# A change to a kernel

A Trainium2 kernel in Tile. Each change is traced through the code before it is run; then its result is given, and at the end why.

## The inputs

From the reference program:

~~~python
D_MODEL = 1024
BATCH = 1
SEQ = 256
DEPTH = 2
N_MIXERS = 2
HEAD_DIM = 64
FOX_HEADS = D_MODEL // HEAD_DIM
DIL_HEADS = D_MODEL // HEAD_DIM
DIL_CONFIGS = ((128, 1), (512, 4), (2048, 16))
N_DIL_GROUPS = len(DIL_CONFIGS)
ROPE_THETA = 500000.0
ROPE_DIM = HEAD_DIM // 4
D_FF = 2816
Q_BLOCK = 128
EPS = 1e-6
MACARON_WEIGHT = 0.5
N_SUBLAYERS = 3
N_FOX_LAYERS = (DEPTH + 1) // 2
N_DIL_LAYERS = DEPTH // 2
FOX_IN = 3 * FOX_HEADS * HEAD_DIM + FOX_HEADS
DIL_IN = N_DIL_GROUPS * 3 * DIL_HEADS * HEAD_DIM
kernel_name = "hybrid_fox_dilated_macaron_adaln"
_drawn_inputs = setup_inputs
def setup_inputs(seed: int = 0) -> dict:
    key = jax.random.key(seed)
    ks = jax.random.split(key, 20)
    D = D_MODEL
    nrm = jax.random.normal
    x = nrm(ks[0], (BATCH, SEQ, D), jnp.float32)
    c = nrm(ks[1], (BATCH, D), jnp.float32)
    offs = jax.random.randint(ks[2], (BATCH, 1), 0, 4096, dtype=jnp.int32)
    positions = (offs + jnp.arange(SEQ, dtype=jnp.int32)[None, :]).astype(jnp.int32)
    mod_w = nrm(ks[3], (DEPTH, D, N_SUBLAYERS * 3 * D), jnp.float32) * (0.5 * D ** -0.5)
    mod_b = nrm(ks[4], (DEPTH, N_SUBLAYERS * 3 * D), jnp.float32) * 0.01
    norm_g = 1.0 + 0.02 * nrm(ks[5], (DEPTH, N_SUBLAYERS, D), jnp.float32)
    ffn_w_gate = nrm(ks[6], (DEPTH, 2, D, D_FF), jnp.float32) * D ** -0.5
    ffn_w_up = nrm(ks[7], (DEPTH, 2, D, D_FF), jnp.float32) * D ** -0.5
    ffn_w_down = nrm(ks[8], (DEPTH, 2, D_FF, D), jnp.float32) * D_FF ** -0.5
    fox_w_in = nrm(ks[9], (N_FOX_LAYERS, D, FOX_IN), jnp.float32) * D ** -0.5
    fox_b_f = jax.random.uniform(ks[10], (N_FOX_LAYERS, FOX_HEADS), jnp.float32, 1.0, 6.0)
    fox_q_g = 1.0 + 0.02 * nrm(ks[11], (N_FOX_LAYERS, HEAD_DIM), jnp.float32)
    fox_k_g = 1.0 + 0.02 * nrm(ks[12], (N_FOX_LAYERS, HEAD_DIM), jnp.float32)
    fox_w_out = nrm(ks[13], (N_FOX_LAYERS, FOX_HEADS * HEAD_DIM, D), jnp.float32) * (FOX_HEADS * HEAD_DIM) ** -0.5
    dil_w_in = nrm(ks[14], (N_DIL_LAYERS, D, DIL_IN), jnp.float32) * D ** -0.5
    dil_q_g = 1.0 + 0.02 * nrm(ks[15], (N_DIL_LAYERS, N_DIL_GROUPS, HEAD_DIM), jnp.float32)
    dil_k_g = 1.0 + 0.02 * nrm(ks[16], (N_DIL_LAYERS, N_DIL_GROUPS, HEAD_DIM), jnp.float32)
    dil_w_out = nrm(ks[17], (N_DIL_LAYERS, DIL_HEADS * HEAD_DIM, D), jnp.float32) * (DIL_HEADS * HEAD_DIM) ** -0.5
    return {"x": x, "c": c, "positions": positions, "mod_w": mod_w, "mod_b": mod_b,
            "norm_g": norm_g, "ffn_w_gate": ffn_w_gate, "ffn_w_up": ffn_w_up,
            "ffn_w_down": ffn_w_down, "fox_w_in": fox_w_in, "fox_b_f": fox_b_f,
            "fox_q_g": fox_q_g, "fox_k_g": fox_k_g, "fox_w_out": fox_w_out,
            "dil_w_in": dil_w_in, "dil_q_g": dil_q_g, "dil_k_g": dil_k_g, "dil_w_out": dil_w_out}
def setup_inputs(seed=0):
    import zlib
    import numpy as np
    out = dict(_drawn_inputs(seed))
    spreads = {}
    factors = {'mod_b': 5.295,
     'norm_g': 8.0,
     'fox_q_g': 8.0,
     'fox_k_g': 8.0,
     'dil_q_g': 8.0,
     'dil_k_g': 8.0}
    for name, (base, spread) in spreads.items():
        noise = np.random.default_rng([zlib.crc32(name.encode()), seed]).standard_normal(out[name].shape)
        drawn = base * np.exp(spread * noise) if base else spread * noise
        out[name] = __import__('jax').numpy.asarray(drawn.astype(out[name].dtype))
    for name, factor in factors.items():
        out[name] = (out[name] * factor).astype(out[name].dtype)
    return out
~~~

## The kernel

This version passes the check below. Parts that the changes do not touch are left out, as marked.

~~~python
import heapq
from collections import deque
from contextlib import ExitStack
import concourse.bass as bass
import concourse.tile as tile
from concourse import mybir
from concourse._compat import with_exitstack
F32 = mybir.dt.float32
F32R = mybir.dt.float32r
I32 = mybir.dt.int32
BF16 = mybir.dt.bfloat16
AF = mybir.ActivationFunctionType
OP = mybir.AluOpType
AX = mybir.AxisListType
P = 128
D = 1024
S = 256
NT = S // P
KT = D // P
DFF = 2816
NF = DFF // P
H = 16
HD = 64
HG = 4
ROPE = 8
lo8, hi8 = slice(0, ROPE), slice(ROPE, 2 * ROPE)
OPEN_PE = 0
OPEN_GROUPS = (2, 2, 2, 2)
OPEN_HEAD = 4
OPEN_HOLD = 2
LO_BUFS = 2
T_FOX = 3
T_DIL = 3
PV_FOX = 2
PV_DIL = 2
FOX_FIRST = (6, 7, 7, 7)
FOX_PV = (0, 0, 14, 0)
CUM_DELAY = 8
FOX_ORDER = (("v", 0), ("qk", 0), ("qk", 1), ("v", 1), ("qk", 2), ("qk", 3), ("v", 2), ("v", 3))
DIL_FIRST = 8
DIL_PV = 14
WBUFS = 7
LAG = 4
FIRST = 4
TURN1 = 3
PUMP_FFN = 50
PUMP_FOX = 32
PUMP_DIL = 70
MOD_DELAY = 4
ACT_DELAY = 3
NORM_FOX = 5
NORM_DIL = 6
RAWS = 4
AHEAD = 6
MAN = 0
RI_DELAY = 1
SLACK = 50000.0
AT_LEAST = 2
BEHIND = 2
SLIP = 1000.0
REL = 1
QUIET0 = 5
QUIET1 = 0
QUIETM = 8
HEAD_GAP = 2
MODS_A = ((0, 0, 2), (0, 1, 0), (0, 1, 1))
MODS_FOX = ((0, 1, 2), (0, 2, 0), (0, 2, 1))
MODS_B = ((0, 2, 2), (1, 0, 0), (1, 0, 1))
MODS_B2 = ((1, 0, 2), (1, 1, 0), (1, 1, 1))
MODS_DIL = ((1, 1, 2), (1, 2, 0), (1, 2, 1))
MODS_C = ((1, 2, 2),)
NG = H // HG
CUM = P
GW = HG * HD
DIL = ((128, 1), (512, 4), (2048, 16))
ND = len(DIL)
EPS = 1e-6
NEG = -1.0e30
BIG = 3.0e38
MAGIC = 12582912.0
INV_FREQ = ("0x1.0000000000000p+0", "0x1.8d275e0000000p-3", "0x1.3411900000000p-5", "0x1.ddee9c0000000p-8",
            "0x1.72ba440000000p-10", "0x1.1f91f00000000p-12", "0x1.be21880000000p-15", "0x1.5a0f4e0000000p-17")
INV_2PI = (0.1591796875, -2.4743378162384033e-05, -1.0300027497578412e-09)
TWO_PI = 6.283185307179586
PI_IN = 3.1415925
@with_exitstack
def trunk_kernel(ctx, tc, x_in, c_in, positions, mod_w, mod_b, norm_g, w_gate, w_up, w_down,
                 fox_w_in, fox_b_f, fox_q_g, fox_k_g, fox_w_out,
                 dil_w_in, dil_q_g, dil_k_g, dil_w_out, out, n_sub=6):
    nc = tc.nc
    const = ctx.enter_context(tc.tile_pool(name="const", bufs=1))
    main = ctx.enter_context(tc.tile_pool(name="main", bufs=1))
    rawp = ctx.enter_context(tc.tile_pool(name="raw", bufs=1))
    wp = ctx.enter_context(tc.tile_pool(name="wp", bufs=WBUFS))
    dp = ctx.enter_context(tc.tile_pool(name="dp", bufs=1, space=bass.MemoryType.DRAM))
    ps = ctx.enter_context(tc.tile_pool(name="ps", bufs=1, space=bass.MemoryType.PSUM))
    engines = mybir.EngineType
    ctx.enter_context(tc.manual_schedule(engines={engines.PE, engines.SP}))
    def in_order(on=True):
        return tc.manual_schedule(engines={engines.DVE, engines.Activation, engines.Pool}) if on else ExitStack()
    clock = {"pe": 0.0, "dve": 0.0, "act": 0.0}
    def size(ap):
        n = 1
        for d in ap.shape[1:]:
            n *= d
        return n
    def pe_cost(name, out, ins):
        if name == "transpose":
            return size(out) * 0.86
        return size(out) / 2.4 * (4 if ins[0].dtype == F32 else 1) + 5
    class Timed:
        def __init__(self, key, engine, cost):
            self.key, self.engine, self.cost = key, engine, cost
        def __getattr__(self, name):
            fn = getattr(self.engine, name)
            def run(*args, **kw):
                out = args[0] if args else kw["out"]
                if self.key != "pe":
                    clock[self.key] = max(clock[self.key], clock["pe"] - SLIP)
                clock[self.key] += self.cost(name, out, args[1:])
                return fn(*args, **kw)
            return run
    pe = Timed("pe", nc.tensor, pe_cost)
    dve = Timed("dve", nc.vector, lambda name, out, ins: size(out) * 1.045 + 65)
    act = Timed("act", nc.scalar, lambda name, out, ins: size(out) * 0.92 + 30)
    def late(key):
        return clock[key] > clock["pe"] + SLACK
    def bank():
        return ps.tile([P, 512], F32, tag="bank", bufs=8, name="bank")
    def bank4():
        return ps.tile([P, 4, P], F32, tag="bank", bufs=8, name="bank4")
    now = [0]
    events = []
    def at(delay, fn, mod=False):
        heapq.heappush(events, (now[0] + delay, seq(), fn, mod))
    seq_n = [0]
    def seq():
        seq_n[0] += 1
        return seq_n[0]
    def tick():
        now[0] += 1
        weights.advance()
        while events and events[0][0] <= now[0]:
            heapq.heappop(events)[2]()
    def spread_out(delay, steps):
        def run():
            try:
                next(steps)
                at(2, run)
            except StopIteration:
                pass
        at(delay, run)
    def dram(t, off, ap):
        return bass.AP(tensor=t.tensor, offset=t.offset + off, ap=ap)
    ident = const.tile([P, P], F32, name="ident")
# ... lines 156 to 158 left out
    ones = const.tile([P, P], F32R, name="ones")
    nc.gpsimd.memset(ones.bitcast(F32), 1.0)
    mhalf = const.tile([P, 8], F32, name="mhalf")
    nc.gpsimd.memset(mhalf, -0.5)
    x = []
    for t in range(NT):
        x.append(main.tile([P, D], F32, tag=f"x{t}", name=f"x{t}"))
    hTh = [main.tile([P, KT, P], F32R, name=f"hTh{t}") for t in range(NT)]
    hTl = [main.tile([P, KT, P], F32R, name=f"hTl{t}") for t in range(NT)]
    ccols = const.tile([P, 1, KT], F32, name="ccols")
    gbcol = const.tile([P, 3, KT], F32, name="gbcol")
    ccol, (g00, shift_b, scale_b) = ccols[:, 0, :], (gbcol[:, i, :] for i in range(3))
    quiet = [0, 0]
    class Weights:
        def __init__(self):
            self.plan, self.raws, self.parts, self.stamps = [], [], [], []
            self.loaded = self.hi = self.lo = self.used = self.live = 0
            self.started = False
        def load(self):
            if self.loaded < len(self.plan):
                shape, loads = self.plan[self.loaded]
                raw = rawp.tile([P] + shape, F32, tag="raw", bufs=RAWS, name="raw")
                for view, src in loads(raw):
                    nc.sync.dma_start(view, src)
                self.raws.append(raw)
                self.loaded += 1
        def start(self):
            self.started = True
            for _ in range(RAWS):
                self.load()
        def split_hi(self):
            shape = self.plan[self.hi][0]
            wh = wp.tile([P] + shape, F32R, tag="wh", name="wh")
            wl = wp.tile([P] + shape, F32R, tag="wl", name="wl")
            act.copy(wh, self.raws[self.hi])
            self.parts.append((wh, wl))
            self.stamps.append(now[0])
            self.hi += 1
            self.live += 1
        def split_lo(self):
            wh, wl = self.parts[self.lo]
            dve.tensor_sub(wl, self.raws[self.lo], wh.bitcast(F32))
            self.lo += 1
            self.load()
        def advance(self):
            if self.started and now[0] >= quiet[0]:
                if self.lo < self.hi and self.stamps[self.lo] < now[0] and (
                        self.lo < self.used + AT_LEAST or not late("dve")):
                    self.split_lo()
                if self.hi < min(self.used + AHEAD, self.loaded) and self.live < WBUFS and (
                        self.hi < self.used + AT_LEAST + 1 or not late("act")):
                    self.split_hi()
        def need(self):
            self.used += 1
            while self.lo < self.used:
                if self.hi == self.lo:
                    self.split_hi()
                self.split_lo()
            return self.parts[self.used - 1]
        def release(self):
            def run():
                self.live -= 1
            at(REL, run)
    weights = Weights()
    mods = {}
    class Mods:
        def __init__(self, order):
            self.steps = [(v, k) for v in order for k in range(KT)]
            self.loaded, self.done, self.open = 0, 0, 0
            self.raws, self.biases, self.dst = deque(), deque(), {}
        def start(self):
            z = main.tile([P, D], F32, name="bias")
            nc.gpsimd.memset(z, 0.0)
            self.bias_tile = z
            self.bias(0)
            self.load()
            self.load()
        def bias(self, step):
            if step < len(self.steps):
                l, s, j = self.steps[step][0]
                col = (s * 3 + j) * D
                nc.sync.dma_start(self.bias_tile[0:1, :], mod_b[l:l + 1, col:col + D])
        def load(self):
            if self.loaded < len(self.steps):
                (l, s, j), k = self.steps[self.loaded]
                col = (s * 3 + j) * D
                raw = rawp.tile([P, D], F32, tag="mraw", bufs=2, name="mraw")
                nc.sync.dma_start(raw, mod_w[l, k * P:(k + 1) * P, col:col + D])
                self.raws.append(raw)
                self.loaded += 1
        def run(self):
            v, k = self.steps[self.done]
            l, s, j = v
            if k == 0:
                assert not self.open
                self.open += 1
                self.acc = main.tile([P, D], F32, tag="acc", bufs=1, name="acc")
            acc, raw = self.acc, self.raws.popleft()
            dve.scalar_tensor_tensor(acc, raw, ccol[:, k:k + 1], self.bias_tile if k == 0 else acc,
                                           op0=OP.mult, op1=OP.add)
            self.done += 1
            self.load()
            if k == 0:
                self.bias(self.done - 1 + KT)
            elif k == 2:
                dst = main.tile([P, D], F32, tag=f"mod{j}", name=f"mod{j}")
# ... lines 265 to 269 left out
        def finish(self, v, acc):
            def hi():
                if weights.live >= WBUFS:
                    return at(1, hi)
                ah = wp.tile([P, D], F32R, tag="wh", name="wh")
                al = wp.tile([P, D], F32R, tag="wl", name="wl")
                weights.live += 1
                act.copy(ah, acc)
                at(1, lambda: lo(ah, al))
            def lo(ah, al):
                dve.tensor_sub(al, acc, ah.bitcast(F32))
                for h in range(2):
                    sl = slice(h * 512, (h + 1) * 512)
                    at(MOD_DELAY, lambda sl=sl, h=h: spread(sl, ah[:, sl], al[:, sl], h))
            def spread(sl, ah, al, h):
# ... lines 285 to 288 left out
                if v[2] == 1:
                    dve.scalar_tensor_tensor(dst[:, sl], bp, 1.0, dst[:, sl], op0=OP.add, op1=OP.mult)
                elif v[2] == 2 and v[1] != 1:
                    act.activation(dst[:, sl], bp, AF.Copy, scale=0.5)
# ... lines 293 to 299 left out
        def __init__(self, vectors, units):
            self.n, self.units, self.done, self.seen = len(vectors) * KT, units, 0, 0
        def __call__(self):
            self.seen += 1
            self.go(min(self.n, -(-self.n * self.seen // self.units)))
        def go(self, want, force=False):
            if self.done < want and now[0] >= quiet[1] and (
                    force or self.done < want - BEHIND or not late("dve")):
                if vectors.open and vectors.steps[vectors.done][1] == 0:
                    return
                vectors.run()
                self.done += 1
        def flush(self):
            while self.done < self.n or vectors.open:
                self.go(self.n, True)
                tick()
    vectors = Mods(MODS_A + MODS_FOX + MODS_B + MODS_B2 + MODS_DIL + MODS_C)
    def mm3(o, ah, al, wh, wl, first, last):
        pe.matmul(o, ah, wh, start=first, stop=False)
        pe.matmul(o, ah, wl, start=False, stop=False)
        pe.matmul(o, al, wh, start=False, stop=last)
    def square(t, h, ss):
        junk = main.tile([P, 512], BF16, tag="junk", bufs=2, name="junk")
        act.activation(junk, x[t][:, h * 512:(h + 1) * 512], AF.Square, scale=1.0 / 32.0,
                             accum_out=ss[:, h:h + 1])
    def rms_scale(ss):
        ms = main.tile([P, 1], F32, tag="msq", bufs=4, name="msq")
        dve.scalar_tensor_tensor(ms, ss[:, 0:1], EPS, ss[:, 1:2], op0=OP.add, op1=OP.add)
        rs = main.tile([P, 1], F32, tag="rs", bufs=4, name="rs")
        nc.gpsimd.tensor_tensor(rs, ms, mhalf[:, 0:1], op=OP.pow)
        return rs
    class Boundary:
        def __init__(self, t, ys, l, s):
            self.t, self.ys, self.gate = t, ys, mods[l, s, 2]
            self.next = (l, s + 1) if s < 2 else (l + 1, 0)
            self.last = self.next[0] * 3 + self.next[1] >= n_sub
            self.ss = main.tile([P, 2], F32, tag="ss", bufs=4, name="ss")
            self.g, self.u = {}, {}
        def half(self, h):
            return slice(h * 512, (h + 1) * 512)
        def gated(self, h):
            self.g[h] = main.tile([P, 512], F32, tag="gy", bufs=2, name="gy")
            dve.tensor_mul(self.g[h], self.ys[h], self.gate[:, self.half(h)])
        def add(self, h):
            t, sl = self.t, self.half(h)
            dve.tensor_add(x[t][:, sl], x[t][:, sl], self.g[h])
            if self.last:
                dst = out[0].rearrange("(j r) d -> r j d", r=NT)[t] if n_sub > 3 else out[0, t * P:(t + 1) * P, :]
                nc.sync.dma_start(dst[:, sl], x[t][:, sl])
            else:
                square(t, h, self.ss)
        def gain(self, h):
            if not self.last:
                self.u[h] = main.tile([P, 512], F32, tag="u", bufs=3, name="u")
                dve.tensor_mul(self.u[h], x[self.t][:, self.half(h)], mods[self.next + (1,)][:, self.half(h)])
        def root(self):
            if not self.last:
                self.rs = rms_scale(self.ss)
        def scale(self, h):
            if not self.last:
                dve.scalar_tensor_tensor(self.u[h], self.u[h], self.rs, mods[self.next + (0,)][:, self.half(h)],
                                               op0=OP.mult, op1=OP.add)
        def turn(self, h, low=True):
            if self.last:
                return
            t, tp, ks = self.t, bank4(), slice(h * 4, (h + 1) * 4)
            for k in range(4):
                pe.transpose(tp[:, k, :], self.u[h][:, k * P:(k + 1) * P], ident)
            act.copy(hTh[t][:, ks, :], tp)
            self.low = lambda: dve.tensor_sub(hTl[t][:, ks, :], tp, hTh[t][:, ks, :].bitcast(F32))
            if low:
                self.low()
    def two_tiles(n, n_first, products, pump):
        ready = []
        def run(i, t):
            products(i, ready[i], t)
            tick()
        def both(i):
            run(i, 1)
            weights.release()
# ... lines 380 to 388 left out
    def plan_out(n_k, src):
        for k in range(n_k):
            weights.plan.append(([D], lambda raw, k=k: [(raw, src[k * P:(k + 1) * P, :])]))
    def out_phase(n_k, ah, al, l, s, pump, ready=None):
        ys = [[bank() for _ in range(2)] for _ in range(NT)]
        def products(k, w, t, halves=(0, 1)):
            while ready is not None and (k, t) not in ready:
                tick()
            for h in halves:
                sl = slice(h * 512, (h + 1) * 512)
                mm3(ys[t][h], ah(t, k), al(t, k), w[0][:, sl], w[1][:, sl], k == 0, k == n_k - 1)
# ... lines 400 to 403 left out
        def last_units(t, h):
            for i in range(LAG):
                if len(ws) <= i:
                    ws.append(weights.need())
                products(n_k - LAG + i, ws[i], t, (h,))
                if t == 1 and h == 1:
                    weights.release()
                if i % 2:
                    tick()
        last_units(0, 0)
        b0.gated(0)
        b0.add(0)
        b0.gain(0)
        last_units(0, 1)
        quiet[0] = now[0] + QUIET0
        b0.gated(1)
        b0.add(1)
        b0.gain(1)
        b0.root()
# ... lines 423 to 426 left out
        at(2, lambda: b1.gated(0))
        at(3, lambda: b1.add(0))
        at(3, lambda: b0.last or b0.low())
        last_units(1, 0)
        last_units(1, 1)
        quiet[0:2] = now[0] + QUIET1, now[0] + QUIETM
        b1.gated(1)
        b1.add(1)
        b1.gain(0)
        b1.root()
# ... lines 437 to 442 left out
    def plan_ffn(l, i, opened):
        wg, wu = w_gate[l, i], w_up[l, i]
        def rows(src, u, c0, n):
            return src[2 * u * P:(2 * u + 2) * P, c0:c0 + n].rearrange("(k p) n -> p k n", p=P)
        for c, (c0, src) in enumerate((c0, src) for c0 in range(0, 2560, 512) for src in (wg, wu)):
            if c >= opened:
                for u in range(KT // 2):
                    weights.plan.append(([2, 512], lambda raw, u=u, c0=c0, src=src: [(raw, rows(src, u, c0, 512))]))
        for u in range(KT // 2):
            weights.plan.append(([2, 512], lambda raw, u=u: [(raw[:, :, 0:256], rows(wg, u, 2560, 256)),
                                                             (raw[:, :, 256:512], rows(wu, u, 2560, 256))]))
        plan_out(NF, w_down[l, i])
    def ffn(l, i, s, pool, n_first, new_mods, permute=False, opening=None):
        pump = Pump(new_mods, PUMP_FFN)
        aTh = pool.tile([P, NT, NF, P], F32R, tag="aTh", name="aTh")
        aTl = pool.tile([P, NT, NF, P], F32R, tag="aTl", name="aTl")
        def proj(lead=0):
            o = [bank() for _ in range(NT)]
            def products(u, w, t):
                for kk in range(2):
                    k = 2 * u + kk
                    mm3(o[t], hTh[t][:, k, :], hTl[t][:, k, :], w[0][:, kk, :], w[1][:, kk, :], k == 0, k == KT - 1)
            two_tiles(KT // 2, lead, products, pump)
            return o
        def silu(gp, n):
            sg = pool.tile([P, 512], F32, tag="sg", bufs=4, name="sg")
            act.activation(sg[:, 0:n], gp, AF.Silu)
            return sg
        def evacuate(dh, dl, src):
            act.copy(dh, src)
            dve.tensor_sub(dl, src, dh.bitcast(F32))
# ... lines 474 to 509 left out
    def open_trunk(wg, wu, pool):
        c8 = pool.tile([KT, P], F32, name="c8")
        gb8 = pool.tile([3 * KT, P], F32, name="gb8")
        warm = pool.tile([P, 8], F32, name="warm")
# ... lines 514 to 521 left out
        def columns(rows, n, cols):
            cps = bank()
            pe.transpose(cps[:, 0:n * KT], rows, ident[0:n * KT, 0:n * KT])
            dve.tensor_copy(cols.rearrange("p a k -> p (a k)"), cps[:, 0:n * KT])
        columns(c8, 1, ccols)
        xT = pool.tile([P, NT, KT, P], F32, name="xT")
# ... lines 528 to 534 left out
        def normalize(t):
            ss = main.tile([P, 2], F32, tag="ss", bufs=4, name="ss")
# ... lines 537 to 539 left out
            def half(h):
                xn = main.tile([P, 512], F32, tag="u", bufs=3, name="u")
                dve.tensor_scalar(xn, x[t][:, h * 512:(h + 1) * 512], rs, None, op0=OP.mult)
                tp = bank4()
                for k in range(4):
                    pe.transpose(tp[:, k, :], xn[:, k * P:(k + 1) * P], ident)
                act.copy(xT[:, t, h * 4:(h + 1) * 4, :], tp)
            return [lambda: half(0), lambda: half(1)]
        def load_mod(q, rows):
            k0, n = groups[q]
            for k in range(rows.start, rows.stop, 2):
                raw = pool.tile([P, 2, 2, 2 * P], F32, tag="oraw", bufs=8, name="oraw")
                for i in range(2):
                    one = raw[:, i, :, 0:n * P]
                    nc.sync.dma_start(one, dram(mod_w, (k + i) * P * 9 * D + k0 * P, [[9 * D, P], [D, 2], [1, n * P]]))
                    raws[q, k + i] = one
        def load_weights(q):
            k0, n = groups[q]
            for k in range(k0, k0 + n):
                rows = slice(k * P, (k + 1) * P)
                raw = rawp.tile([P, 2, 512], F32, tag="raw", bufs=RAWS, name="raw")
                nc.sync.dma_start(raw[:, 0], wg[rows, 0:512])
                nc.sync.dma_start(raw[:, 1], wu[rows, 0:512])
                ws[0, k] = raw
                if k % 2 == 0:
                    raw = rawp.tile([P, 2, 512], F32, tag="raw", bufs=RAWS, name="raw")
                    nc.sync.dma_start(raw, wg[k * P:(k + 2) * P, 512:1024].rearrange("(k p) n -> p k n", p=P))
                    ws[1, k] = raw
        def split(key):
            raw = ws[key]
            wh = wp.tile([P, 2, 512], F32R, tag="wh", name="wh")
            wl = wp.tile([P, 2, 512], F32R, tag="wl", name="wl")
            act.copy(wh, raw)
            dve.tensor_sub(wl, raw, wh.bitcast(F32))
            ws[key] = wh, wl
            uses[key] = NT * (1 + key[0])
            weights.live += 1
        accs = {}
        def reduce(q, rows, extra=()):
            n = groups[q][1]
            for k in rows:
                if k < 2:
                    accs[q, k] = pool.tile([P, 2, 2 * P], F32, tag=f"cacc{k}", bufs=2, name=f"cacc{k}")[:, :, 0:n * P]
                    dve.tensor_scalar(accs[q, k], raws[q, k], ccol[:, k:k + 1], None, op0=OP.mult)
                else:
                    dve.scalar_tensor_tensor(accs[q, k % 2], raws[q, k], ccol[:, k:k + 1], accs[q, k % 2],
                                                   op0=OP.mult, op1=OP.add)
                if extra:
                    extra.pop(0)()
        def modulate(q, between):
# ... lines 590 to 600 left out
            sb = pool.tile([P, 2, 2], F32, tag="sb", bufs=4, name="sb")
            dve.scalar_tensor_tensor(sb[:, 1, 0:n], cp[:, n:2 * n], 1.0, scale_b[:, ks], op0=OP.add, op1=OP.add)
            dve.tensor_mul(sb[:, 1, 0:n], sb[:, 1, 0:n], g00[:, ks])
            dve.tensor_add(sb[:, 0, 0:n], cp[:, 0:n], shift_b[:, ks])
            hk = pool.tile([P, NT, 2, P], F32, tag="hk", bufs=2, name="hk")
            for i in range(n):
                dve.tensor_scalar(hk[:, :, i, :], xT[:, :, k0 + i], sb[:, 1, i:i + 1], sb[:, 0, i:i + 1],
                                        op0=OP.mult, op1=OP.add)
            for t in range(NT):
                opened[0] = act.copy(hTh[t][:, ks, :], hk[:, t, 0:n])
                opened[1] = dve.tensor_sub(hTl[t][:, ks, :], hk[:, t, 0:n], hTh[t][:, ks, :].bitcast(F32))
        def pieces(q):
            k0, n = groups[q]
            r = []
            for k in range(k0, k0 + n):
                for t in range(NT):
                    r.append((k, t, [(0, k, 0, 0), (0, k, 1, 1)]))
            for t in range(NT):
                r.append((k0, t, [(1, k - k % 2, k % 2, 2) for k in range(k0, k0 + n)]))
            return r
        def products(piece):
            k, t, parts = piece
            for w, wk, i, o in parts:
                wh, wl = ws[w, wk]
                kk = k if w == 0 else wk + i
                mm3(outs[o][t], hTh[t][:, kk, :], hTl[t][:, kk, :], wh[:, i], wl[:, i], kk == 0, kk == KT - 1)
            for key in {p[0:2] for p in parts}:
                uses[key] -= 1 if key[0] == 0 else len(parts)
                if not uses[key]:
                    weights.release()
            tick()
        def keys(q):
            k0, n = groups[q]
            return [kw for k in range(k0, k0 + n) for kw in ([(0, k), (1, k)] if k % 2 == 0 else [(0, k)])]
        nq = len(groups)
        head, rest = range(0, OPEN_HEAD), range(OPEN_HEAD, KT - OPEN_PE)
        load_mod(0, range(KT))
        load_weights(0)
        halves = normalize(0) + normalize(1)
        reduce(0, range(KT - OPEN_PE), halves)
        columns(gb8, 3, gbcol)
        backlog = []
        for q in range(nq):
            todo = keys(q)
            if q:
                load_weights(q)
                reduce(q, rest)
            def between():
                split(todo.pop(0))
            modulate(q, between)
            while todo:
                split(todo.pop(0))
            if q + 1 < nq:
                load_mod(q + 1, range(KT))
                reduce(q + 1, head)
            else:
                weights.start()
            for piece in backlog:
                products(piece)
            todo = pieces(q)
            cut = len(todo) if q == nq - 1 else max(0, len(todo) - OPEN_HOLD)
            for piece in todo[:cut]:
                products(piece)
            backlog = todo[cut:]
        return outs
    def causal(ap, nblk, base):
        nc.gpsimd.affine_select(out=ap, in_=ap, compare_op=OP.is_ge, fill=NEG, base=base,
                                pattern=[[-1, nblk * P]], channel_multiplier=1)
    def head_norm(o, pool, then):
        sq = pool.tile([P, 8, HD], F32, tag="sq", bufs=1, name="sq")
        act.activation(sq.rearrange("p a b -> p (a b)"), o, AF.Square, scale=0.125)
        ms = pool.tile([P, 8], F32, tag="hms", bufs=3, name="hms")
        dve.tensor_reduce(ms, sq, axis=AX.X, op=OP.add)
        nc.gpsimd.tensor_scalar(ms, ms, EPS, None, op0=OP.add)
        rs = pool.tile([P, 8], F32, tag="hrs", bufs=3, name="hrs")
        nc.gpsimd.tensor_tensor(rs, ms, mhalf, op=OP.pow)
        def scale():
            qn = pool.tile([P, 8, HD], F32, tag="qn", bufs=2, name="qn")
            dve.tensor_tensor(qn, o.rearrange("p (a b) -> p a b", b=HD),
                                    rs[:, :, None].to_broadcast([P, 8, HD]), op=OP.mult)
            then(qn)
        at(HEAD_GAP, scale)
    def head_transpose(qn, qT, kT, t, gain):
        tp = bank4()
        for b in range(4):
            pe.transpose(tp[:, b, :], qn[:, 2 * b:2 * b + 2, :].rearrange("p a b -> p (a b)"), ident)
        tok = slice(t * P, (t + 1) * P)
        dve.tensor_scalar(qT[:, :, tok], tp[:, 0:2, :], gain, None, op0=OP.mult)
        act.copy(kT[:, :, tok], tp[:, 2:4, :])
    def attention(g, first, gap, delays, pv_first, logits, mask, vblk, oTh, oTl, done, pool):
        steps = [(i, t) for i in range(HG) for t in range(NT)]
        ob = [None] * NT
        sums = pool.tile([P, NT, HG], F32, tag="sums", bufs=2, name="sums")
        pts = {}
        def scores(i, t):
            n, m = mask(t)
            lg = bank()
            logits(i, t, lg)
            lo = pool.tile([P, 512], F32, tag="lo", bufs=LO_BUFS, name="lo")
            nm = pool.tile([P, 1], F32, tag="nm", bufs=4, name="nm")
            dve.tensor_tensor_reduce(out=lo[:, 0:n], in0=lg[:, 0:n], in1=m, scale=-1.0, scalar=BIG,
                                           op0=OP.add, op1=OP.min, accum_out=nm)
            act.activation(lo[:, 0:n], lo[:, 0:n], AF.Exp, bias=nm, scale=-1.0,
                                 accum_out=sums[:, t, i:i + 1])
            pts[i, t] = lo
        def turn(i, t):
            n, _ = mask(t)
            nb = n // P
            lo = pts[i, t]
            tp = bank4()
            for b in range(nb):
                pe.transpose(tp[:, b, :], lo[:, b * P:(b + 1) * P], ident)
            pt = pool.tile([P, 4, P], F32, tag="pt", bufs=4, name="pt")
            act.copy(pt[:, 0:nb, :], tp[:, 0:nb, :])
            pts[i, t] = pt
        def values(i, t):
            if ob[0] is None:
                ob[0] = ps.tile([P, HG // 2, NT, P], F32, tag="bank", bufs=8, name="obank")
            o = ob[0][(i % 2) * HD:(i % 2 + 1) * HD, i // 2, t, :]
            vb = vblk(i, t)
            for b, v in enumerate(vb):
                pe.matmul(o, v, pts[i, t][:, b, :], start=b == 0, stop=b == len(vb) - 1)
        def close():
            ri = pool.tile([P, NT, HG], F32, tag="ri", bufs=2, name="ri")
            dve.reciprocal(ri, sums)
            wide = pool.tile([P, NT, HG, HD], F32, tag="on", bufs=2, name="wide")
            act.copy(wide, ri[:, :, :, None].to_broadcast([P, NT, HG, HD]))
            at(RI_DELAY, lambda: normalize(wide))
        def normalize(wide):
            rb = ps.tile([P, HG // 2, NT, P], F32, tag="bank", bufs=8, name="rbank")
            for pair in range(HG // 2):
                for t in range(NT):
                    cols = wide[:, t, 2 * pair:2 * pair + 2, :].rearrange("p a b -> p (a b)")
                    pe.matmul(rb[:, pair, t, :], cols, ident, start=True, stop=True)
            on = pool.tile([P, HG // 2, NT, P], F32, tag="on", bufs=2, name="on")
            act.copy(on, rb)
            dve.tensor_mul(on, ob[0], on)
            ks = slice(2 * g, 2 * g + 2)
            for t in range(NT):
                act.copy(oTh[t][:, ks, :], on[:, :, t, :])
                dve.tensor_sub(oTl[t][:, ks, :], on[:, :, t, :], oTh[t][:, ks, :].bitcast(F32))
                done.update(((2 * g, t), (2 * g + 1, t)))
        for s, (i, t) in enumerate(steps):
            base = first + s * gap
            at(base, lambda i=i, t=t: scores(i, t))
            at(base + delays[0], lambda i=i, t=t: turn(i, t))
            at(max(pv_first + s * gap, base + sum(delays)), lambda i=i, t=t: values(i, t))
        at(max(pv_first, first + sum(delays)) + (len(steps) - 1) * gap, close)
    def plan_in(w, cols, kk):
        def loads(raw, u):
            r, c = [], 0
            for c0, n in cols:
                r.append((raw[:, :, c:c + n], w[u * kk * P:(u + 1) * kk * P, c0:c0 + n].rearrange("(k p) n -> p k n", p=P)))
                c += n
            return r
        for u in range(KT // kk):
            weights.plan.append(([kk, sum(n for _, n in cols)], lambda raw, u=u: loads(raw, u)))
    def in_proj(width, kk, pump, n_first=0):
        o = [bank() for _ in range(NT)]
        def products(u, wt, t):
            for i in range(kk):
                k = u * kk + i
                mm3(o[t][:, 0:width], hTh[t][:, k, :], hTl[t][:, k, :], wt[0][:, i, :], wt[1][:, i, :],
                    k == 0, k == KT - 1)
        two_tiles(KT // kk, n_first, products, pump)
        return o
    def fox_tables():
        masks = []
        for t in range(NT):
            m = const.tile([P, (t + 1) * P], F32, name=f"fmask{t}")
            nc.gpsimd.memset(m, 0.0)
            causal(m, t + 1, t * P)
            masks.append(m)
        tri = const.tile([P, P], F32, name="tri")
        nc.gpsimd.memset(tri, -1.0)
        nc.gpsimd.affine_select(out=tri, in_=tri, compare_op=OP.is_ge, fill=0.0, base=0,
                                pattern=[[1, P]], channel_multiplier=-1)
        neg1 = const.tile([P, P], F32, name="neg1")
        nc.gpsimd.memset(neg1, -1.0)
        idr = const.tile([CUM, H], F32R, name="idr")
        nc.gpsimd.memset(idr.bitcast(F32), 0.0)
        for r in (0, 2 * H):
            dve.tensor_copy(idr[r:r + H, :], ident[r:r + H, r:r + H])
        gcol = const.tile([P, 2], F32, name="fgcol")
        for i, gsrc in enumerate((fox_q_g, fox_k_g)):
            for r in range(2):
                nc.sync.dma_start(gcol[r * HD:(r + 1) * HD, i:i + 1], gsrc.rearrange("o d -> d o"))
        bf = const.tile([P, NT, H], F32, name="bf")
        for t in range(NT):
            nc.sync.dma_start(bf[:, t, :], dram(fox_b_f, 0, [[0, P], [1, H]]))
        yield
        gain = const.tile([P, 1], F32, name="fgain")
        dve.scalar_tensor_tensor(gain, gcol[:, 0:1], HD ** -0.5, gcol[:, 1:2], op0=OP.mult, op1=OP.mult)
        tabs["fox"] = masks, tri, neg1, idr, gain, bf
    def plan_fox():
        w = fox_w_in[0]
        for kind, g in FOX_ORDER:
            if kind == "v":
                plan_in(w, [(2 * D + g * GW, GW)] + ([(3 * D, H)] if g == 0 else []), 2 if g == 0 else 4)
            else:
                plan_in(w, [(g * GW, GW), (D + g * GW, GW)], 2)
        plan_out(KT, fox_w_out[0])
    def fox(l, pool, n_first):
        pump = Pump(MODS_FOX, PUMP_FOX)
        masks, tri, neg1, idr, gain, bf = tabs["fox"]
        done = set()
        oTh = [pool.tile([P, KT, P], F32R, tag=f"oTh{t}", name=f"oTh{t}") for t in range(NT)]
        oTl = [pool.tile([P, KT, P], F32R, tag=f"oTl{t}", name=f"oTl{t}") for t in range(NT)]
        fl = pool.tile([P, NT, CUM], F32, name="fl")
        nc.gpsimd.memset(fl, 0.0)
        ncum = pool.tile([CUM, S], F32R, name="ncum")
        def forget(v):
            z = pool.tile([P, NT, H], F32, name="fz")
            for t in range(NT):
                dve.tensor_add(z[:, t, :], v[t][:, GW:GW + H], bf[:, t, :])
            e = pool.tile([P, NT, H], F32, name="fe")
            dve.scalar_tensor_tensor(e, z, -1.0, z, op0=OP.mult, op1=OP.max)
            act.activation(e, e, AF.Exp, scale=-1.0)
            u = pool.tile([P, NT, H], F32, name="fu")
            ln = pool.tile([P, NT, H], F32, name="fln")
            d = pool.tile([P, NT, H], F32, name="fd")
            ru = pool.tile([P, NT, H], F32, name="fru")
            def log():
                dve.tensor_scalar(u, e, 1.0, None, op0=OP.add)
                act.activation(ln, u, AF.Ln)
                dve.scalar_tensor_tensor(d, u, -1.0, e, op0=OP.add, op1=OP.subtract)
                dve.reciprocal(ru, u)
                dve.tensor_mul(d, d, ru)
            def close():
                dve.tensor_sub(ln, d, ln)
                for r in (0, 2 * H):
                    dve.scalar_tensor_tensor(fl[:, :, r:r + H], z, 0.0, ln, op0=OP.min, op1=OP.add)
            at(2, log)
            at(4, close)
        def cumulate():
            for t in range(NT):
                cols = slice(t * P, (t + 1) * P)
                cp = bank()[0:CUM, 0:P]
                for b in range(t + 1):
                    pe.matmul(cp, fl[:, b, :], tri if b == t else neg1, start=b == 0, stop=b == t)
                act.copy(ncum[:, cols], cp)
                low = slice(2 * H, 3 * H)
                dve.tensor_sub(ncum[low, cols], cp[low, :], ncum[low, cols].bitcast(F32))
        def heads(g, qT, kT):
            def logits(i, t, lg):
                h = g * HG + i
                lo_p, pair, n = (i % 2) * HD, i // 2, (t + 1) * P
                pe.matmul(lg[:, 0:S], idr[:, h:h + 1].to_broadcast([CUM, P]), ncum, start=True, stop=False)
                pe.matmul(lg[:, 0:n], qT[lo_p:lo_p + HD, pair, t * P:(t + 1) * P],
                          kT[lo_p:lo_p + HD, pair, 0:n], start=False, stop=True)
            return (logits, lambda t: ((t + 1) * P, masks[t]),
                    lambda i, t: [vt[g][b][:, i * HD:(i + 1) * HD] for b in range(t + 1)])
        vt = {}
        qkT = {}
        def do_v(g):
            lead = n_first if g == 0 else 0
            vp = in_proj(GW + (H if g == 0 else 0), 2 if g == 0 else 4, pump, lead)
            v = [pool.tile([P, GW], F32, tag=f"v{t}", bufs=3, name=f"v{t}") for t in range(NT)]
            for t in range(NT):
                act.copy(v[t], vp[t][:, 0:GW])
            if g == 0:
                forget(vp)
                at(CUM_DELAY, cumulate)
            vt[g] = v
        def do_qk(g):
            qk = in_proj(2 * GW, 2, pump)
            qT = pool.tile([P, 2, S], F32, tag="qT", bufs=2, name="qT")
            kT = pool.tile([P, 2, S], F32, tag="kT", bufs=2, name="kT")
            for t in range(NT):
                head_norm(qk[t], pool, lambda qn, t=t: at(
                    NORM_FOX + t - HEAD_GAP, lambda: head_transpose(qn, qT, kT, t, gain)))
            qkT[g] = qT, kT
        def do_heads(g):
            attention(g, FOX_FIRST[g], 1, (T_FOX, PV_FOX), FOX_PV[g], *heads(g, *qkT[g]), oTh, oTl, done, pool)
        for kind, g in FOX_ORDER:
            if kind == "v":
                do_v(g)
            else:
                do_qk(g)
                do_heads(g)
        out_phase(KT, lambda t, k: oTh[t][:, k, :], lambda t, k: oTl[t][:, k, :], l, 1, pump, done)
    def rope_tables(pool, cpool):
        n8 = ROPE
        def tiny(name, dt=F32):
            return pool.tile([P, NT, n8], dt, name=name)
        pi = pool.tile([P, NT], I32, name="posi")
        for t in range(NT):
            nc.sync.dma_start(pi[:, t:t + 1], positions[0].rearrange("(j r o) -> r j o", r=NT, o=1)[t])
        yield
        pf = pool.tile([P, NT], F32, name="posf")
        dve.tensor_copy(pf, pi)
        inv = pool.tile([P, n8], F32, name="inv")
        for j in range(n8):
            nc.gpsimd.memset(inv[:, j:j + 1], float.fromhex(INV_FREQ[j]))
        ang = tiny("ang")
        dve.tensor_tensor(ang, pf[:, :, None].to_broadcast([P, NT, n8]),
                                inv[:, None, :].to_broadcast([P, NT, n8]), op=OP.mult)
        ah = tiny("angh", F32R)
        dve.tensor_copy(ah, ang)
        al = tiny("angl")
        dve.tensor_sub(al, ang, ah.bitcast(F32))
        rnd = tiny("rnd")
        def wrap(v):
            dve.tensor_scalar(rnd, v, MAGIC, None, op0=OP.add)
            dve.tensor_scalar(rnd, rnd, MAGIC, None, op0=OP.subtract)
            dve.tensor_sub(v, v, rnd)
            yield
        turns = tiny("turns")
        term = tiny("term")
        first = True
        for cst in reversed(INV_2PI):
            for part in (al, ah.bitcast(F32)):
                o = turns if first else term
                dve.tensor_scalar(o, part, cst, None, op0=OP.mult)
                yield from wrap(o)
                if not first:
                    dve.tensor_add(turns, turns, term)
                    yield from wrap(turns)
                first = False
        res = []
        for name, shift in (("cos", 0.25), ("sin", 0.0)):
            a = tiny(name)
            dve.tensor_scalar(a, turns, shift, None, op0=OP.add)
            yield from wrap(a)
            dve.tensor_scalar(a, a, TWO_PI, PI_IN, op0=OP.mult, op1=OP.min)
# ... lines 926 to 930 left out
    def dil_tables():
        pool = const
        gb = main.tile([P, 2, ND, HD], F32, tag="gy", bufs=2, name="gb")
        gcol = pool.tile([P, 2, ND], F32, name="gcol")
        for i, gsrc in enumerate((dil_q_g, dil_k_g)):
            nc.sync.dma_start(gb[:, i], dram(gsrc, 0, [[0, P], [HD, ND], [1, HD]]))
            for r in range(2):
                nc.sync.dma_start(gcol[r * HD:(r + 1) * HD, i, :], gsrc[0].rearrange("g d -> d g"))
        cos, sin = yield from rope_tables(pool, const)
        gain = pool.tile([P, ND], F32, name="gain")
        dve.scalar_tensor_tensor(gain, gcol[:, 0], HD ** -0.5, gcol[:, 1], op0=OP.mult, op1=OP.mult)
        for r in range(2):
            dve.memset(gain[r * HD:r * HD + 2 * ROPE, :], HD ** -0.5)
        ctab = pool.tile([P, NT, ND, 2, 2 * ROPE], F32, name="ctab")
        stab = pool.tile([P, NT, ND, 2, 2 * ROPE], F32, name="stab")
        for t in range(NT):
            for i in range(2):
                cb = cos[:, t, None, :].to_broadcast([P, ND, ROPE])
                sb = sin[:, t, None, :].to_broadcast([P, ND, ROPE])
                dve.tensor_tensor(ctab[:, t, :, i, lo8], gb[:, i, :, lo8], cb, op=OP.mult)
                dve.tensor_tensor(ctab[:, t, :, i, hi8], gb[:, i, :, hi8], cb, op=OP.mult)
                dve.scalar_tensor_tensor(stab[:, t, :, i, lo8], gb[:, i, :, hi8], -1.0, sb,
                                               op0=OP.mult, op1=OP.mult)
                dve.tensor_tensor(stab[:, t, :, i, hi8], gb[:, i, :, lo8], sb, op=OP.mult)
                yield
        masks = [pool.tile([P, 4, P], F32, name=f"dmask{t}") for t in range(NT)]
        its = {}
        for b in range(2, 4):
            its[b] = main.tile([P, P], I32, tag="junk", bufs=2, name="mi")
            nc.gpsimd.iota(its[b], pattern=[[-1, P]], base=P, channel_multiplier=1)
        yield
        for b in range(2, 4):
            d = DIL[b - 1][1]
            assert d % NT == 0
            dve.tensor_scalar(its[b], its[b], d // NT - 1, None, op0=OP.bitwise_and)
            for t in range(NT):
                dve.tensor_scalar(masks[t][:, b, :], its[b], 0.0, NEG, op0=OP.not_equal, op1=OP.mult)
            yield
        for t in range(NT):
            m = masks[t]
            for b in range(4):
                window = DIL[max(b - 1, 0)][0]
                off = t - b if b < 2 else 0
                if b < 2:
                    nc.gpsimd.memset(m[:, b, :], 0.0)
                nc.gpsimd.affine_select(out=m[:, b, :], in_=m[:, b, :], compare_op=OP.is_ge, fill=NEG, base=off,
                                        pattern=[[-NT, P]], channel_multiplier=NT)
                if window < S:
                    nc.gpsimd.affine_select(out=m[:, b, :], in_=m[:, b, :], compare_op=OP.is_ge, fill=NEG,
                                            base=window - off, pattern=[[NT, P]], channel_multiplier=-NT)
        tabs["dil"] = masks, ctab, stab, gain
    def plan_dil():
        w = dil_w_in[0]
        def col(g, i, hg):
            return (g * 3 + i) * D + hg * GW
        for hg in range(NG):
            for g in range(ND):
                plan_in(w, [(col(g, 0, hg), GW), (col(g, 1, hg), GW)], 2)
            plan_in(w, [(col(0, 2, hg), GW), (col(1, 2, hg), GW)], 2)
            plan_in(w, [(col(2, 2, hg), GW)], 4)
        plan_out(KT, dil_w_out[0])
    def dilated(l, pool, n_first):
        pump = Pump(MODS_DIL, PUMP_DIL)
        masks, ctab, stab, gain = tabs["dil"]
        done = set()
        oTh = [pool.tile([P, KT, P], F32R, tag=f"oTh{t}", name=f"oTh{t}") for t in range(NT)]
        oTl = [pool.tile([P, KT, P], F32R, tag=f"oTl{t}", name=f"oTl{t}") for t in range(NT)]
        def rope(qn, t, g):
            q4 = qn.rearrange("p (i h) d -> p i h d", i=2)
            a = pool.tile([P, 2, HG, 2 * ROPE], F32, tag="ra", bufs=2, name="ra")
            b = pool.tile([P, 2, HG, 2 * ROPE], F32, tag="rb", bufs=2, name="rb")
            def tab(tb, sl, n):
                return tb[:, t, g, :, None, sl].to_broadcast([P, 2, HG, n])
            both = slice(0, 2 * ROPE)
            dve.tensor_tensor(a, q4[:, :, :, both], tab(ctab, both, 2 * ROPE), op=OP.mult)
            dve.tensor_tensor(b[:, :, :, lo8], q4[:, :, :, hi8], tab(stab, lo8, ROPE), op=OP.mult)
            dve.tensor_tensor(b[:, :, :, hi8], q4[:, :, :, lo8], tab(stab, hi8, ROPE), op=OP.mult)
            dve.tensor_tensor(q4[:, :, :, both], a, b, op=OP.add)
        def heads(qTs, kTs, vs):
            def logits(i, t, lg):
                lo_p, pair = (i % 2) * HD, i // 2
                c = 0
                for g in range(ND):
                    keys = slice(0, S) if g == 0 else slice(t * P, (t + 1) * P)
                    n = keys.stop - keys.start
                    pe.matmul(lg[:, c:c + n], qTs[g][lo_p:lo_p + HD, pair, t * P:(t + 1) * P],
                                     kTs[g][lo_p:lo_p + HD, pair, keys], start=True, stop=True)
                    c += n
            def vblk(i, t):
                hs = slice(i * HD, (i + 1) * HD)
                return [vs[0][0][:, hs], vs[1][0][:, hs], vs[t][1][:, hs], vs[t][2][:, hs]]
            return logits, lambda t: (4 * P, masks[t].rearrange("p b n -> p (b n)")), vblk
        for hg in range(NG):
            last = hg == NG - 1
            qTs, kTs = [], []
            for g in range(ND):
                qk = in_proj(2 * GW, 2, pump, n_first if hg == 0 and g == 0 else 0)
                qT = pool.tile([P, 2, S], F32, tag=f"qT{g}", bufs=1, name=f"qT{g}")
                kT = pool.tile([P, 2, S], F32, tag=f"kT{g}", bufs=1, name=f"kT{g}")
                for t in range(NT):
                    def then(qn, t=t, g=g, qT=qT, kT=kT):
                        rope(qn, t, g)
                        at(NORM_DIL + t - HEAD_GAP,
                           lambda: head_transpose(qn, qT, kT, t, gain[:, g:g + 1]))
                    head_norm(qk[t], pool, then)
                qTs.append(qT)
                kTs.append(kT)
            vs = [[] for _ in range(NT)]
            attention(hg, DIL_FIRST, 1 if last else 2, (T_DIL, PV_DIL), DIL_PV, *heads(qTs, kTs, vs), oTh, oTl, done, pool)
            vp = in_proj(2 * GW, 2, pump)
            for t in range(NT):
                v = pool.tile([P, 2, GW], F32, tag=f"v{t}", bufs=1, name=f"v{t}")
                act.copy(v.rearrange("p g n -> p (g n)"), vp[t])
                vs[t] += [v[:, 0, :], v[:, 1, :]]
            vp = in_proj(GW, 4, pump)
            for t in range(NT):
                v = pool.tile([P, GW], F32, tag=f"w{t}", bufs=1, name=f"w{t}")
                act.copy(v, vp[t][:, 0:GW])
                vs[t].append(v)
        out_phase(KT, lambda t, k: oTh[t][:, k, :], lambda t, k: oTl[t][:, k, :], l, 1, pump, done)
    def permute_tokens():
        half = P // NT
        spill = dp.tile([S, D], F32, name="spill")
        for t in range(NT):
            nc.sync.dma_start(spill[t * P:(t + 1) * P, :], x[t])
        def reload():
            for r in range(NT):
                x[r] = main.tile([P, D], F32, tag=f"x{r}", name=f"xp{r}")
                nc.sync.dma_start(x[r], spill.rearrange("(j r) d -> r j d", r=NT)[r])
        at(4, reload)
    tabs = {}
    plan_ffn(0, 0, 3)
    plan_fox()
    plan_ffn(0, 1, 0)
    plan_ffn(1, 0, 0)
    plan_dil()
    plan_ffn(1, 1, 0)
    with tc.tile_pool(name="open", bufs=1) as op, in_order():
        opening = open_trunk(w_gate[0, 0], w_up[0, 0], op)
    with tc.tile_pool(name="ffnA", bufs=1) as fp, in_order(MAN & 1):
        vectors.start()
        spread_out(12, fox_tables())
        ffn(0, 0, 0, fp, 0, MODS_A, opening=opening)
    if n_sub == 1:
        return
    with tc.tile_pool(name="fox", bufs=1) as ap, in_order(MAN & 4):
        fox(0, ap, FIRST)
    if n_sub == 2:
        return
    with tc.tile_pool(name="ffnB", bufs=1) as fp, in_order(MAN & 2):
        at(20, permute_tokens)
        ffn(0, 1, 2, fp, FIRST, MODS_B, permute=True)
        if n_sub == 3:
            return
        spread_out(12, dil_tables())
        ffn(1, 0, 0, fp, FIRST, MODS_B2)
    if n_sub == 4:
        return
    with tc.tile_pool(name="dil", bufs=1) as ap, in_order(MAN & 8):
# ... lines 1090 to 1092 left out
    with tc.tile_pool(name="ffnC", bufs=1) as fp, in_order(MAN & 2):
        ffn(1, 1, 2, fp, FIRST, MODS_C)
_INS = ['x', 'c', 'positions', 'mod_w', 'mod_b', 'norm_g', 'ffn_w_gate', 'ffn_w_up', 'ffn_w_down',
        'fox_w_in', 'fox_b_f', 'fox_q_g', 'fox_k_g', 'fox_w_out',
        'dil_w_in', 'dil_q_g', 'dil_k_g', 'dil_w_out']
_OUTS = [((1, S, D), 'float32')]
def build(inputs, **kw):
# ... lines 1100 to 1103 left out
    for name in _INS:
        a = _np.ascontiguousarray(inputs[name])
        arrays[f"in_{name}_dram"] = a
        args.append(nc.dram_tensor(f"in_{name}_dram", a.shape, mybir.dt.from_np(a.dtype), kind="ExternalInput").ap())
    for i, (shape, dtype) in enumerate(_OUTS):
        dt = mybir.dt.from_np(_np.dtype(dtype))
        args.append(nc.dram_tensor(f"out_{i}_dram", shape, dt, kind="ExternalOutput").ap())
# ... lines 1111 to 1113 left out
def kernel(**inputs):
    from concourse.bass_utils import run_bass_kernel_spmd as _run
    nc, arrays = build(inputs)
    r = _run(nc, [arrays], core_ids=[0])
    return r.results[0]["out_0_dram"]
~~~

## The check

Each version is built for the chip and then run in the instruction-level simulator with its race detector on. The run must end, and the outputs must be finite and agree with the reference within bounds. A version can fail by a data race, a semaphore race, a deadlock, NaN or inf, wrong values, a read of memory that it has not written, or a refusal by the build. The simulator fills memory that was never written with NaN and refuses most reads of bytes that still belong to an earlier tile. Tile gives a tile its slot at its first write; tiles of one tag take their slots in the order in which the code first writes them, while other ready work may be reordered; a deadlock over slots is found when the kernel is built.

## Change 1, to the kernel above

~~~diff
--- before.py
+++ after.py
@@ -33,23 +33,23 @@
 T_DIL = 3
 PV_FOX = 2
 PV_DIL = 2
-FOX_FIRST = (6, 7, 7, 7)
+FOX_FIRST = (7, 7, 7, 7)
 FOX_PV = (0, 0, 14, 0)
 CUM_DELAY = 8
 FOX_ORDER = (("v", 0), ("qk", 0), ("qk", 1), ("v", 1), ("qk", 2), ("qk", 3), ("v", 2), ("v", 3))
 DIL_FIRST = 8
-DIL_PV = 14
+DIL_PV = 15
 WBUFS = 7
 LAG = 4
 FIRST = 4
 TURN1 = 3
 PUMP_FFN = 50
 PUMP_FOX = 32
-PUMP_DIL = 70
+PUMP_DIL = 60
 MOD_DELAY = 4
 ACT_DELAY = 3
 NORM_FOX = 5
-NORM_DIL = 6
+NORM_DIL = 9
 RAWS = 4
 AHEAD = 6
 MAN = 0
~~~

### Trace

1. The diff has one hunk of constants.
 - `FOX_FIRST` entry 0 goes 6 to 7: the tick of the first `scores` of fox group 0, and so its `turn`, `values` and `close` (tags `lo`, `pt`, `sums`, `bank`).
 - `DIL_PV` goes 14 to 15: the earliest tick of `values` in the dilated layer.
 - `PUMP_DIL` goes 70 to 60: the pace of `Pump(MODS_DIL, ...)` over `mraw`, `acc`, `mod*`.
 - `NORM_DIL` goes 6 to 9: the tick of `head_transpose` after `rope`, which writes `qT{g}` and `kT{g}` (bufs=1) and reads `qn` (bufs=2).

2. `FOX_FIRST`. Let T be the tick at which `do_qk(0)` gets its projection. `head_norm` posts `scale` at T+2, which posts `head_transpose` at `NORM_FOX + t - HEAD_GAP`, hence T+5 and T+6. Scores now run at T+7 to T+14, `turn` at T+10 to T+17, values at T+12 to T+19, `close` at T+19. Does a later projection overwrite qT first? `qk1` ends at T+8 and takes the second of two buffers. The `qk2` tile is written after `qk1` (8 ticks), `v1` (`kk=4`, 4 ticks) and `qk2` (8 ticks), so near T+25. Group 0 has finished its reads of qT by T+14. `cumulate` was posted 8 ticks after `v0`, which ended 8 ticks before T, so `ncum` is written at T. This place is sound.

3. `DIL_PV`. Let T be the tick after the third q/k projection of one `hg`. `attention` is called there. `values` for s=0 runs at `max(15 + 0, 8 + 5)` = T+15. The two value projections end at T+8 (four units of two tiles) and T+12 (two units of two tiles), so `vs[t]` has its three entries by T+12. The list is complete before `vblk` indexes it.

4. `PUMP_DIL`. `want` is `min(self.n, ...)` with n = 24, so a smaller divisor only brings vectors forward. `go` runs one step per call and returns when `vectors.open` is set at a vector's first step. The lines of `run`, `finish` and `spread` that hand over `mod{j}` are partly left out; nothing printed ties the number 60 to a bound.

5. `NORM_DIL`, the qn buffers. Does a third `qn` appear before the first two are read? With projection g ending at T0, `scale` runs at T0+2 for both t, and the transposes at T0+2+9+t-2, that is T0+9 and T0+10. The next projection ends at T0+8 and its `scale` runs at T0+10. At that tick the heap orders by `seq()`: the transpose for t=1 was posted at T0+2, the new `scale` at T0+8, so the transpose is issued first. The two slots suffice in issue order.

6. `NORM_DIL`, against the scores. For g=2 the loop calls `head_norm(qk[t], pool, then)` for t=0 and 1 at T; then, with no `tick()` between, `attention(hg, DIL_FIRST, ...)` is called at T. Its first event is `at(base, ...)` with base = 8: `scores(0, 0)` at T+8. The transposes for g=2 are at T+9 (t=0) and T+10 (t=1). Before the change they were at T+6 and T+7, ahead of T+8. For g=0 and g=1 they fall at T-7, T-6 and T+1, T+2, still early enough.

7. What `scores(0, 0)` reads at T+8: `logits` runs `for g in range(ND)`, and for g=2 issues `pe.matmul(lg[:, c:c + n], qTs[2][0:64, 0, 0:128], kTs[2][0:64, 0, 0:128], ...)`. Who has written those bytes? Only `head_transpose`, through `dve.tensor_scalar(qT[:, :, tok], ...)` and `act.copy(kT[:, :, tok], ...)`, and this call is one tick later. At hg=0 the tags `qT2` and `kT2` have had no write at all, so the tile has no slot and no data when the matmul is traced.

8. Next trip: `scores(0, 1)` at hg=0 (gap 2) is at T+10, the same tick as the transpose for t=1. Its event was posted at T, the transpose at T+2, so the scores come first and read columns 128 to 255 of `qT2` unwritten. At hg=3 (gap 1) s=1 falls at T+9, again before T+10. Every `hg` repeats the fault with a fresh tile. Does generated synchronisation repair it? Dependencies follow the traced order; a read traced before its write gets an ordering of the write after the read, not the reverse.

9. Weighing. The fox shift, the values delay and the pump pace close on the printed lines. The transpose delay puts the first dilated scores before the only writers of `qT2`/`kT2`, on every schedule, in the first head group. The forecast is a read of memory never written; NaN would be the next appearance of the same fault, and a build stop on the unallotted slot a further one.

Verdict before the run: it reads memory that it has not written, or goes out of bounds (chance of passing: 3 in 100).

### Result

The version read memory that it had not written, or went out of bounds.

~~~text
RuntimeError: Attempt to read data for sbuf tensor qT2_7105 (id: 1322) accessed memory that's potentially conflicting with
  - aTl_5043 (line 458, id: 954)
~~~

## Trying a fix

Steps 6 and 7 found it: `qT2_7105` is read at T+8 before its first write at T+9; bytes of `aTl_5043` lie there. The first scores must follow; `DIL_FIRST = 10` supplies this and keeps `NORM_DIL = 9`. Step 8's second read is mended too.

~~~diff
--- before.py
+++ after.py
@@ -38,5 +38,5 @@
 CUM_DELAY = 8
 FOX_ORDER = (("v", 0), ("qk", 0), ("qk", 1), ("v", 1), ("qk", 2), ("qk", 3), ("v", 2), ("v", 3))
-DIL_FIRST = 8
+DIL_FIRST = 10
 DIL_PV = 15
 WBUFS = 7
~~~

Scores of tile 0 run at T+10, after its transpose at T+9; tile 1 follows at T+12, or T+11 in the last group, after T+10. Values stay at T+15. The last scores, at T+24, precede the next write of `qT0` at T+29. In the last group more scores overlap the four output banks, but one `ob`, two `lg` and one `tp` still make eight. That bank margin is the chief risk. Chance of passing: 87 in 100.

The patched version passed the check.

The run confirms that scores placed after the transposes cure the fault, with `PUMP_DIL = 60` and `NORM_DIL = 9` kept; the bank count was not tested alone, and the patched version was not run on a chip. The patch gives up two ticks of the scores' early start. With `NORM_DIL` at 9, 10 is the smallest start: at T+9 the scores, posted first, would still precede the transpose. By the same count `NORM_DIL = 7` with `DIL_FIRST = 8` also keeps each read behind its write; that pair was not run.

## Why change 1 failed

The deciding rule, that most reads of bytes which still belong to an earlier tile are refused, is the simulator's, stated under "The check". PE is under `tc.manual_schedule`, so the early matmul stays ahead of the late transposes. Before the change only the gap between `NORM_DIL` and `DIL_FIRST` protected these lines. A chip would be harmed as well: by the code's order the matmul would multiply stale bytes (not run).

The trace in hindsight. Steps 6 to 8 decided it and hold in the recount.

The result settles the doubt of step 9: the read reached memory and was refused there, with neither a build stop nor NaN.

The pump timing of step 4 and the tick counts through `two_tiles` rested on partly left-out lines. The patched version keeps `PUMP_DIL` at 60 and `DIL_PV` at 15 and passes, which bears out these two values together, though neither was run alone and the tick counts were not measured. With `DIL_FIRST` at 10 the sum 10+3+2 equals 15, so `DIL_PV` no longer delays the values by itself.

To carry over. When a change raises a delay in a tick-scheduled kernel such as `NORM_DIL`, add up the whole event chain to the last writer of the bytes that each read takes and compare it with the tick of that read; at an equal tick the event posted first runs first. Here the read starts at `DIL_FIRST`, and the writer to count is that of the projection that finishes last.
